# A change to a kernel

A Trainium2 kernel in raw Bass for eight cores. Each change is traced through the code before it is run; then its result is given, and at the end why.

## The inputs

From the reference program:

~~~python
D_MODEL = 1024
BATCH = 8
SEQ = 4096
DEPTH = 1
HEAD_DIM = 64
MIX_WIDTH = D_MODEL
ATT_WIDTH = MIX_WIDTH // 2
CONV_WIDTH = MIX_WIDTH - ATT_WIDTH
N_ATT_HEADS = ATT_WIDTH // HEAD_DIM
N_CONV_GROUPS = CONV_WIDTH // HEAD_DIM
N_GROUPS = N_ATT_HEADS + N_CONV_GROUPS
CONV_K = 3
D_FF = 256 * ((8 * D_MODEL // 3 + 255) // 256)
Q_BLOCK = 128
N_MOD = 9
EPS = 1e-6
IN_COLS = 3 * ATT_WIDTH + N_ATT_HEADS + 3 * CONV_WIDTH
def setup_inputs(seed: int = 0) -> dict:
    key = jax.random.key(seed)
    ks = jax.random.split(key, 20)
    f32 = jnp.float32
    D = D_MODEL
    def nrm(k, shape, fan_in):
        return jax.random.normal(k, shape, f32) * (fan_in ** -0.5)
    def gain(k, n):
        return 1.0 + 0.02 * jax.random.normal(k, (n,), f32)
    return {
        "x": jax.random.normal(ks[0], (BATCH, SEQ, D), f32),
        "c": jax.random.normal(ks[1], (BATCH, D), f32),
        "ada_w": nrm(ks[2], (D, N_MOD * D), D),
        "ada_b": 0.02 * jax.random.normal(ks[3], (N_MOD * D,), f32),
        "norm1_g": gain(ks[4], D),
        "ffn1_w_gate": nrm(ks[5], (D, D_FF), D),
        "ffn1_w_up": nrm(ks[6], (D, D_FF), D),
        "ffn1_w_down": nrm(ks[7], (D_FF, D), D_FF),
        "norm2_g": gain(ks[8], D),
        "w_in": nrm(ks[9], (D, IN_COLS), D),
        "forget_bias": 3.0 + 3.0 * jax.random.uniform(ks[10], (N_ATT_HEADS,), f32),
        "conv_w": nrm(ks[11], (CONV_K, CONV_WIDTH), CONV_K),
        "group_norm_g": gain(ks[12], MIX_WIDTH),
        "w_out": nrm(ks[13], (MIX_WIDTH, D), MIX_WIDTH),
        "norm3_g": gain(ks[14], D),
        "ffn2_w_gate": nrm(ks[15], (D, D_FF), D),
        "ffn2_w_up": nrm(ks[16], (D, D_FF), D),
        "ffn2_w_down": nrm(ks[17], (D_FF, D), D_FF),
        "final_g": gain(ks[18], D),
    }
~~~

## The kernel

This version passes the check below. Parts that the changes do not touch are left out, as marked.

~~~python
from contextlib import ExitStack
import numpy as np
import concourse.bass as bass
import concourse.mybir as mybir
from concourse.bass_utils import run_bass_kernel_spmd
F32 = mybir.dt.float32
BF16 = mybir.dt.bfloat16
AF = mybir.ActivationFunctionType
ALU = mybir.AluOpType
NB = 8
TB = 512
NFC = 22
EPS = 1e-6
NEG = -30000.0
FH = ((0, 12), (12, 10))
NSLOT = 5
NSLOT1 = 8
TAIL = 60
REST = 70
N_CONST = 19
IN_UNITS = [(0, 256), (256, 256), (512, 256), (768, 256), (1024, 256), (1280, 264),
            (1544, 256), (1800, 256), (2056, 256), (2312, 256), (2568, 256), (2824, 256)]
IN_ORDER = (4, 5, 0, 1, 2, 3, 8, 10, 6, 9, 11, 7)
class Eng:
    def __init__(self, e):
        self.e = e
        self.seen = {}
    def wait_ge(self, sem, n):
        if n > self.seen.get(id(sem), 0):
            self.e.wait_ge(sem, n)
            self.seen[id(sem)] = n
class Banks:
    def __init__(self, banks):
        self.banks = banks
        self.turn = {}
        self.until = {}
        self.bank = {}
        self.end = {}
    def next(self, ring):
        k = self.turn.get(ring, 0)
        self.turn[ring] = k + 1
        return ring[k % len(ring)]
    def take(self, name, b, sem, n):
        self.bank[name] = b
        before = self.until.get(b)
        self.until[b] = (sem, n)
        return before
    def close(self, name):
        self.end[name] = len(self.end) + 1
    def tile(self, name):
        return self.banks[self.bank[name]]
WIDE = (0, 1, 2, 3, 4, 5, 6, 7)
FRING = (6, 7)
EARLY = 4
FRING4 = (2, 6, 3, 7)
def build_program():
    nc = bass.Bass("TRN2", target_bir_lowering=False)
    def din(name, shape):
        return nc.dram_tensor(name, shape, F32, kind="ExternalInput")
# ... lines 60 to 72 left out
    out_d = nc.dram_tensor("outc", [NB, 128, 8 * TB], F32, kind="ExternalOutput")
    def dscr(name, shape, dt=BF16):
        return nc.dram_tensor(name, shape, dt, kind="Internal")
# ... lines 76 to 82 left out
    hm_d = dscr("hms", [NB, 128, 8 * TB])
    with ExitStack() as st:
        base = [nc.sbuf_base + (-nc.sbuf_base) % 64]
        def at(name, off, shape, dt):
            return nc.alloc_sbuf_tensor_at(name, shape, dt, offset=off)
        def room(nbytes):
            off = base[0]
            base[0] += nbytes + (-nbytes) % 32
            return off
        def sem(name):
            return st.enter_context(nc.semaphore(name))
# ... lines 94 to 96 left out
        KT = at("KT", o_arena, [128, 4, 8 * TB], BF16)
# ... lines 98 to 125 left out
        sq = [at(f"sq{k}", (o_sq if k < 4 else o_osb) + 1024 * (k % 4), [128, TB], BF16) for k in range(8)]
# ... lines 127 to 159 left out
        pbanks = [st.enter_context(nc.psum_tensor(f"pb{k}", [128, 512], F32)) for k in range(8)]
# ... lines 161 to 173 left out
        d_hms = [sem(f"d_hms{k}") for k in range(8)]
# ... lines 175 to 180 left out
        a_h1, a_h2, a_h3 = sem("a_h1"), sem("a_h2"), sem("a_h3")
        a_silu, a_th, a_csb, a_bsb, a_y1 = sem("a_silu"), sem("a_th"), sem("a_csb"), sem("a_bsb"), sem("a_y1")
        a_gsq, a_gln, a_grs, a_q, a_v = sem("a_gsq"), sem("a_gln"), sem("a_grs"), sem("a_q"), sem("a_v")
        a_gcs, a_gcl, a_gcr = sem("a_gcs"), sem("a_gcl"), sem("a_gcr")
# ... lines 185 to 189 left out
        v_yT, v_k, v_z, v_v, v_cum, v_g = sem("v_yT"), sem("v_k"), sem("v_z"), sem("v_v"), sem("v_cum"), sem("v_g")
        v_bias, v_po, v_out, v_f = sem("v_bias"), sem("v_po"), sem("v_out"), sem("v_f")
        G = Banks(pbanks)
# ... lines 193 to 198 left out
        def nkb_of(i):
            return 4 * i + 4
        def pair_steps(i):
            return [(pr, kb) for pr in range(4) for kb in range(nkb_of(i))]
        def step0(i):
            return sum(4 * nkb_of(j) for j in range(i))
        def norms_in_order():
            order = [("n1", 0), ("n1", 1), ("n1", 2)]
            for i in range(2, NB):
                order += [("n2", i - 1), ("n1", i + 1)]
            order.append(("n2", NB - 1))
            for i in range(1, NB):
                order.append(("n3", i - 1))
                if i < NB - 1:
                    order.append(("nf", i - 1))
            order += [("n3", NB - 1), ("nf", NB - 2), ("nf", NB - 1)]
            return order
        def ada_at(i, t):
            if i == 0:
                return range(32 + 16 * min(t, 11) // 11, 32 + 16 * min(t + 1, 11) // 11)
            if i == 1:
                return range(48 + 32 * t // NFC, 48 + 32 * (t + 1) // NFC)
            t += NFC * (i - 3)
            return range(80 + 64 * max(0, t) // 88, min(144, 80 + 64 * max(0, t + 1) // 88))
        def later(i, t, n):
            return (i + (t + n) // NFC, (t + n) % NFC)
        HALF_AT = {}
        LOAD_AT = {}
        for i_ in range(NB):
            for t_ in range(NFC):
                for k_ in ada_at(i_, t_):
                    if k_ % 8 == 7:
                        HALF_AT[later(i_, t_, 2 if i_ > 0 else 1)] = k_ // 8
                    if k_ % 2 == 1 and 24 <= k_ // 2 + 2 < 72:
                        LOAD_AT.setdefault(later(i_, t_, 1), []).append(k_ // 2 + 2)
        NORMS = norms_in_order()
        sq_before = {}
        for m, name in enumerate(NORMS):
            norm_no[name] = m
            sq_before[name] = 8 * m
        def tensor_program(e):
            pe = Eng(e)
            def open_group(name, sem, n, bank=None):
                before = G.take(name, G.next(WIDE) if bank is None else bank, sem, n)
                if before is not None:
                    pe.wait_ge(before[0], before[1])
                return G.tile(name)
            def close_group(mm, name):
                mm.then_inc(pe_done, 1)
                G.close(name)
            def unit(name):
                if name not in unit_no:
                    n = unit_no[name] = len(unit_no)
                    pe.wait_ge(d_ws[n % NSLOT], 16 * (n // NSLOT + 1))
                return wsl[unit_no[name] % NSLOT]
            def unit_used(name, group):
                unit_end[unit_no[name]] = G.end[group]
            def mod_half(n):
                v, hc = n // 2, n % 2
                pe.wait_ge(v_ada, 8 * n + 8)
                ps = open_group(("mod", v, hc), v_modc, n + 1)
                for f in range(4):
                    mm = e.matmul(ps[:, f:f + 1], mod_acc[n % 2][:, f * 128:(f + 1) * 128], ones_f[:, 0:1],
                                  start=True, stop=True)
                close_group(mm, ("mod", v, hc))
            def norm_stats(kind, i):
                m = norm_no[(kind, i)]
                ps = open_group((kind, i), a_ln, m + 1)
                for dc in range(8):
                    pe.wait_ge(a_sq, sq_before[(kind, i)] + dc + 1)
                    mm = e.matmul(ps[:], mean_b[:], sq[dc][:], start=(dc == 0), stop=(dc == 7))
                close_group(mm, (kind, i))
            def ffn1(i):
                for h, (f0, nf) in enumerate(FH):
                    for fc in range(f0, f0 + nf):
                        n = NFC * i + fc
                        for kind, W, sem in (("g1", W1g, a_silu), ("u1", W1u, v_act)):
                            if i == 0 and fc % 2 == 0:
                                pe.wait_ge(d_w1[fc + (kind == "u1")], 16)
                            ps = open_group((kind, i, fc), sem, n + 1)
                            for kc in range(8):
                                pe.wait_ge(a_h1, 8 * i + kc + 1)
                                mm = e.matmul(ps[:], W[:, fc, kc, :], hT[:, kc, :], start=(kc == 0), stop=(kc == 7))
                            close_group(mm, (kind, i, fc))
# ... lines 283 to 288 left out
                    for dc in range(8):
                        m = 16 * i + 8 * h + dc
                        ps = open_group(("d1", i, h, dc), v_dn1, m + 1)
                        if i == 0:
                            pe.wait_ge(d_wc1[dc], 16 * (h + 1))
                        else:
                            pe.wait_ge(d_ws1[dc], 16 * (2 * i + h - 1))
                        dv = wd1[m % NSLOT1][:, 0:nf * 128].rearrange("p (j d) -> p j d", j=nf)
                        for j in range(nf):
                            pe.wait_ge(v_act, NFC * i + f0 + j + 1)
                            mm = e.matmul(ps[:], dv[:, j, :], actT[:, j, :], start=(j == 0), stop=(j == nf - 1))
                        close_group(mm, ("d1", i, h, dc))
            def gn_conv(i, n):
                pe.wait_ge(a_gcs, 4 * i + n + 1)
                ps = open_group(("gc", i, n), a_gcl, 4 * i + n + 1, n % 2 if i <= EARLY else 2 * (n % 2))
                mm = e.matmul(ps[:], blk_b[:], sq[n % 2][:], start=True, stop=True)
                close_group(mm, ("gc", i, n))
            tile_no = [0]
            def in_proj(i):
                if i > 0:
                    pe.wait_ge(d_hml, 16 * i)
                v0v = unit(("in", i, 4))[:, 0:2048].rearrange("p (k f) -> p k f", k=8)
                v1v = unit(("in", i, 5))[:, 0:2112].rearrange("p (k f) -> p k f", k=8)
                for tt in range(4):
                    n = 4 * i + tt
                    for what, wv, nw, sem in (("v0", v0v, 256, a_v), ("v1", v1v, 264, v_v)):
                        ps = open_group((what, i, tt), sem, n + 1)
                        for kc in range(8):
                            if i == 0:
                                pe.wait_ge(a_h1, 8 * NB + kc + 1)
                            mm = e.matmul(ps[:, 0:nw], hT[:, kc, tt * 128:(tt + 1) * 128], wv[:, kc, :],
                                          start=(kc == 0), stop=(kc == 7))
# ... lines 321 to 323 left out
                for u in range(4):
# ... lines 325 to 339 left out
                    if u == 2:
                        pe.wait_ge(v_z, 3 * i + 3)
                        ps = open_group(("cum", i), v_cum, 2 * i + 2)
                        e.matmul(ps[:, 0:32], tri_f[:], sp_[:].rearrange("p a h -> p (a h)"), start=True, stop=True)
# ... lines 344 to 346 left out
                for cc in range(4):
                    for what, u0, sem in (("C", 8, a_csb), ("X", 10, v_u), ("B", 6, a_bsb)):
# ... lines 349 to 355 left out
                        unit_used(wname, (what, i, cc))
            def ffn2(i, rings):
                for h, (f0, nf) in enumerate(FH):
                    for j in range(nf):
                        fc = f0 + j
                        n = NFC * i + fc
                        for kind, sem in (("g2", v_sg), ("u2", v_act2)):
                            wname = (kind, i, fc // 2)
                            wv = unit(wname)[:, 0:2048].rearrange("p (k f) -> p k f", k=8)
                            ps = open_group((kind, i, fc), sem, n + 1, G.next(rings[-1]))
                            for kc in range(8):
                                pe.wait_ge(a_h3, 8 * i + kc + 1)
                                mm = e.matmul(ps[:], wv[:, kc, (fc % 2) * 128:(fc % 2 + 1) * 128], hF[:, kc, :],
                                              start=(kc == 0), stop=(kc == 7))
                                if kc == 7:
                                    close_group(mm, (kind, i, fc))
                                    unit_used(wname, (kind, i, fc))
                                yield (kind, i, fc) if kc == 7 else None
                    for dc in range(8):
                        wname = ("d2", i, h, dc)
                        dv = unit(wname)[:, 0:nf * 128].rearrange("p (j d) -> p j d", j=nf)
                        ps = open_group(("d2", i, h, dc), v_dn2, 16 * i + 8 * h + dc + 1, G.next(rings[-1]))
                        for j in range(nf):
                            pe.wait_ge(v_act2, NFC * i + f0 + j + 1)
                            mm = e.matmul(ps[:], dv[:, j, :], actT[:, j, :], start=(j == 0), stop=(j == nf - 1))
                            if j == nf - 1:
                                close_group(mm, ("d2", i, h, dc))
                                unit_used(wname, ("d2", i, h, dc))
                            yield ("d2", i, h, dc) if j == nf - 1 else None
            def attention(i):
                steps = pair_steps(i)
                nkb = nkb_of(i)
                rings = [FRING4 if i <= EARLY else FRING]
                fgen = ffn2(i - 1, rings) if i > 0 else iter(())
                done = [0]
                def fill(upto, key):
                    while done[0] < upto:
                        name = next(fgen)
                        done[0] += 1
                        if name is not None:
                            closed.setdefault(key, []).append(name)
                def qk(s):
                    pr, kb = steps[s]
                    dq = kb - 4 * i
                    n0 = max(0, dq) * 128
                    pe.wait_ge(a_q, 4 * i + pr + 1)
                    pe.wait_ge(v_k, 4 * (kb // 4) + pr + 1)
                    t = tile_no[0] % 2 if i > EARLY else 0
                    tile_no[0] += 1
                    both = []
                    for half in range(2):
                        ps = open_group(("s", i, s, half), a_p, 2 * (step0(i) + s) + half + 1, 2 * t + half)
                        both.append(ps)
                    for half in range(2):
                        b0 = 64 * half
                        mm = e.matmul(both[half][:, n0:TB], KT[b0:b0 + 64, pr, kb * 128:(kb + 1) * 128],
                                      qT[b0:b0 + 64, pr, n0:TB], start=True, stop=(dq < 0))
                        if dq < 0:
                            close_group(mm, ("s", i, s, half))
                    if dq >= 0:
                        for half in range(2):
                            mm = e.matmul(both[half][:, n0:n0 + 128], ident_b[:], mask_b[:], start=False, stop=True)
                            close_group(mm, ("s", i, s, half))
                def pv(s):
                    pr, kb = steps[s]
                    n0 = max(0, kb - 4 * i) * 128
                    for half in range(2):
                        k = 2 * (step0(i) + s) + half
                        if kb == 0:
                            open_group(("po", i, pr, half), v_po, 8 * i + 2 * pr + half + 1, 4 + half)
                        po = G.tile(("po", i, pr, half))
                        pe.wait_ge(a_v, 4 * i + 4)
                        pe.wait_ge(v_v, 4 * i + 4)
                        pe.wait_ge(p_ones, 1)
                        pe.wait_ge(a_p, k + 1)
                        c0 = 2 * half
                        mm = e.matmul(po[:, n0:TB], Vc[:, kb, pr, c0:c0 + 128], pt[(2 * s + half) % 6][:, n0:TB],
                                      start=(kb == 0), stop=(kb == nkb - 1))
                        if kb == nkb - 1:
                            close_group(mm, ("po", i, pr, half))
                def gn_att(pr):
                    pe.wait_ge(a_gsq, 8 * i + 2 * pr + 2)
                    t = tile_no[0] % 2 if i > EARLY else 0
                    tile_no[0] += 1
                    ps = open_group(("ga", i, pr), a_gln, 4 * i + pr + 1, 2 * t)
                    e.matmul(ps[:], wa_b[0:65, :], osq[0][0:65, :], start=True, stop=False)
                    mm = e.matmul(ps[:], wb_b[:], osq[1][:], start=False, stop=True)
                    close_group(mm, ("ga", i, pr))
                total = 528 - TAIL if i > 0 else 0
                if i == NB - 1:
                    total = 528 - TAIL - REST
                qk(0)
                for s in range(len(steps)):
                    if s + 1 < len(steps) and i > EARLY:
                        qk(s + 1)
                    fill(total * (2 * s + 1) // (2 * len(steps)), (i, s))
                    if s + 1 < len(steps) and i <= EARLY:
                        qk(s + 1)
                    pv(s)
                    fill(total * (2 * s + 2) // (2 * len(steps)), (i, s))
                    if s >= nkb and s % nkb == 2:
                        gn_att(s // nkb - 1)
                    if s == 3 or (s == 5 and i > 0):
                        gn_conv(i, s - 3)
                        gn_conv(i, s - 2)
                        if i == 0:
                            gn_conv(i, 2)
                            gn_conv(i, 3)
                last = len(steps)
                if i > 0:
                    fill(total + TAIL // 2, (i, last))
                gn_att(3)
                if i > 0:
                    fill(total + TAIL, (i, last))
                rings.append(WIDE)
                return fgen
            def out_proj(i):
                for dc in range(8):
                    wname = ("o", i, dc // 2)
                    wv = unit(wname)[:, 0:2048].rearrange("p (k f) -> p k f", k=8)
                    ps = open_group(("out", i, dc), v_out, 8 * i + dc + 1)
                    for n_, kc in enumerate((4, 5, 6, 7, 0, 1, 2, 3)):
                        pe.wait_ge(v_yT, 12 * i + (kc - 3 if kc >= 4 else 4 + 2 * kc + 2))
                        mm = e.matmul(ps[:], wv[:, kc, (dc % 2) * 128:(dc % 2 + 1) * 128], yT[:, kc, :],
                                      start=(n_ == 0), stop=(n_ == 7))
                    close_group(mm, ("out", i, dc))
                    unit_used(wname, ("out", i, dc))
                    if dc == 2 and 0 < i < NB - 1:
                        norm_stats("nf", i - 1)
            pe.wait_ge(p_const, N_CONST)
            norm_stats("n1", 0)
            for n in range(4):
                mod_half(n)
            for i in range(NB):
                ffn1(i)
            for i in range(NB):
# ... lines 492 to 505 left out
        def scalar_program(e):
            act = Eng(e)
            def group(name):
                act.wait_ge(pe_done, G.end[name])
                return G.tile(name)
            def square(kind, i, dc):
                name = (kind, i)
                if kind == "n1":
                    act.wait_ge(d_x[i % 2], 16 * (i // 2 + 1))
                    if i >= 3:
                        act.wait_ge(d_hms[dc], 16 * (i - 2))
                elif kind == "n2":
                    act.wait_ge(v_dn1, 16 * i + 8 + dc + 1)
                elif kind == "n3":
                    act.wait_ge(pe_done, G.end[("ga", i, 3)])
                    act.wait_ge(v_out, 8 * i + dc + 1)
                else:
                    act.wait_ge(pe_done, G.end[("ga", min(i + 1, NB - 1), 3)])
                    act.wait_ge(v_yT, 12 * min(i + 2, NB))
                    act.wait_ge(v_dn2, 16 * i + 8 + dc + 1)
                m = norm_no[name]
                if m > 0:
                    act.wait_ge(pe_done, G.end[NORMS[m - 1]])
                e.activation(sq[dc][:], xb[i % 2][:, dc, :], AF.Square).then_inc(a_sq, 1)
            def rstd(kind, i):
                m = norm_no[(kind, i)]
# ... lines 532 to 546 left out
            def h1(i):
                if i > 0:
                    act.wait_ge(pe_done, G.end[("u1", i - 1, NFC - 1)])
                for dc in range(8):
                    act.wait_ge(v_nm1, 8 * i + dc + 1)
                    c0 = dc if i < NB else 24 + dc
                    e.activation(hT[:, dc, :], nt[dc % 2][:], AF.Identity, bias=modc[:, c0:c0 + 1],
                                 scale=1.0).then_inc(a_h1, 1)
            def h2(i, dc):
                n = 8 * (i - 1) + dc
                act.wait_ge(v_nm2, n + 1)
                if i < NB - 1:
                    dst = sq[dc][:]
                else:
                    dst = h7[:, dc, :]
                e.activation(dst, nt[dc % 2][:], AF.Identity, bias=modc[:, 24 + dc:25 + dc],
                             scale=1.0).then_inc(a_h2, 1)
            def store_h2(i, dc):
                n = 8 * (i - 1) + dc
                act.wait_ge(a_h2, n + 1)
                e.dma_start(out=hm_d[i][:, dc * TB:(dc + 1) * TB], in_=sq[dc][:]).then_inc(d_hms[dc], 16)
            def h3(i, dc):
                act.wait_ge(v_nm3, 8 * i + dc + 1)
                if i == 0 and dc == 0:
                    act.wait_ge(d_hm7, 16)
                e.activation(hF[:, dc, :], nt[dc % 2][:], AF.Identity, bias=modc[:, 48 + dc:49 + dc],
                             scale=1.0).then_inc(a_h3, 1)
            def load_rows(i, t):
                for p in LOAD_AT.get((i, t), ()):
                    act.wait_ge(v_ada, 2 * p - 2)
                    e.dma_start(out=ada_late[p % 2][:], in_=ada_d[p // 8, p // 4 % 2, p % 4]).then_inc(d_adg[p % 2], 16)
            def ffn1(i):
                for fc in range(NFC):
# ... lines 580 to 583 left out
                    load_rows(i, fc)
                    if i > 1 and 1 <= fc <= 4:
                        square("n2", i - 1, 2 * fc - 2)
                        square("n2", i - 1, 2 * fc - 1)
                    if i > 1 and fc == 6:
                        rstd("n2", i - 1)
                    if i > 1 and 7 <= fc <= 10:
                        h2(i - 1, 2 * fc - 14)
                        h2(i - 1, 2 * fc - 13)
                    if i > 1 and 8 <= fc <= 11:
                        store_h2(i - 1, 2 * fc - 16)
                        store_h2(i - 1, 2 * fc - 15)
                    if 16 <= fc <= 19:
                        square("n1", i + 1, 2 * fc - 32)
                        square("n1", i + 1, 2 * fc - 31)
                rstd("n1", i + 1)
                h1(i + 1)
            gcr = [nt[0], nt[1], rs[0], rs[1]]
            def gc_square(i, n):
                act.wait_ge(v_cv, 4 * i + n + 1)
                if n >= 2:
                    act.wait_ge(pe_done, G.end[("gc", i, n - 2)])
                e.activation(sq[n % 2][:], gsrc[n][:], AF.Square).then_inc(a_gcs, 1)
            def gc_rstd(i, n0):
                if i == 0:
                    act.wait_ge(v_nm1, 8 * NB + 8)
# ... lines 610 to 613 left out
                for n in range(n0, n0 + 2):
                    ps = group(("gc", i, n))
                    e.activation(gcr[n][:], ps[:], AF.Ln, bias=EPS, scale=1.0).then_inc(a_gcl, 1)
                for n in range(n0, n0 + 2):
                    act.wait_ge(a_gcl, 4 * i + n + 1)
                    e.activation(gcr[n][:], gcr[n][:], AF.Exp, scale=-0.5).then_inc(a_gcr, 1)
            def gn_ln(i, pr):
                k = 4 * i + pr
                ps = group(("ga", i, pr))
                act.wait_ge(v_yT, 12 * i + (4 + 2 * pr if pr > 0 else 0))
                e.activation(gnr[:], ps[:], AF.Ln, bias=0.0, scale=1.0).then_inc(a_gln, 1)
                act.wait_ge(a_gln, k + 1)
                e.activation(gnr[:], gnr[:], AF.Exp, scale=-0.5).then_inc(a_grs, 1)
            def in_proj(i):
                kind, j = ("n2", NB - 1) if i == 0 else ("n3", i - 1)
                def norm_h(dc):
                    if i == 0:
                        h2(j, dc)
                    else:
                        h3(j, dc)
# ... lines 634 to 653 left out
                for cc in range(4):
# ... lines 655 to 662 left out
                    ps = group(("B", i, cc))
                    act.wait_ge(v_yT, 12 * i)
                    e.copy(gsrc[cc][:], ps[:]).then_inc(a_bsb, 1)
                    act.wait_ge(v_u, m + 1)
                    e.activation(y1[cc % 2][:], ubuf[cc % 2][:, 2:TB + 2], AF.Identity,
                                 scale=vecs[:, 48 + cc:49 + cc]).then_inc(a_y1, 1)
            def tanh(name):
                _, i, fc = name
                n = NFC * i + fc
                ps = group(name)
                act.wait_ge(v_sg, n - 1)
                e.activation(th[n % 2][:], ps[:], AF.Tanh, scale=0.5).then_inc(a_th, 1)
            def tanhs(key):
                for name in closed.get(key, ()):
                    if name[0] == "g2":
                        tanh(name)
            def ga_square(i, pr):
                act.wait_ge(v_po, 8 * i + 2 * pr + 2)
                if pr > 0:
                    act.wait_ge(pe_done, G.end[("ga", i, pr - 1)])
                else:
                    act.wait_ge(pe_done, G.end[("gc", i, 3)])
                e.activation(osq[0][0:65, :], osb[0][0:65, :], AF.Square).then_inc(a_gsq, 1)
                e.activation(osq[1][:], osb[1][:], AF.Square).then_inc(a_gsq, 1)
            def attention(i):
                steps = pair_steps(i)
                nkb = nkb_of(i)
                act.wait_ge(v_bias, i + 1)
                for s, (pr, kb) in enumerate(steps):
                    n0 = max(0, kb - 4 * i) * 128
                    if s == 0:
                        act.wait_ge(v_u, 4 * i + 4)
                    elif s <= 2:
                        act.wait_ge(v_cv, 4 * i + 2 + s)
                    for half in range(2):
                        k = 2 * (step0(i) + s) + half
                        h = 2 * pr + half
                        ps = group(("s", i, s, half))
                        e.activation(pt[(2 * s + half) % 6][:, n0:TB], ps[:, n0:TB], AF.Exp, bias=biasT[:, kb, h:h + 1],
                                     scale=0.125).then_inc(a_p, 1)
                    if s == 2:
                        gc_square(i, 0)
                        gc_square(i, 1)
                    if s == 4:
                        gc_rstd(i, 0)
                        gc_square(i, 2)
                        gc_square(i, 3)
                    if s == (4 if i == 0 else 6):
                        gc_rstd(i, 2)
                    if s >= nkb and s % nkb == 1:
                        ga_square(i, s // nkb - 1)
                    if s >= nkb and s % nkb == 3:
                        gn_ln(i, s // nkb - 1)
                    if s > 0:
                        tanhs((i, s - 1))
                tanhs((i, len(steps) - 1))
                ga_square(i, 3)
                tanhs((i, len(steps)))
                gn_ln(i, 3)
            def out_proj(i):
                if 0 < i < NB - 1:
                    for dc in range(8):
                        square("nf", i - 1, dc)
                    rstd("nf", i - 1)
                for dc in range(8):
                    square("n3", i, dc)
# ... lines 729 to 754 left out
        def vector_program(e):
            dve = Eng(e)
            def group(name):
                dve.wait_ge(pe_done, G.end[name])
                return G.tile(name)
# ... lines 760 to 799 left out
            def mod_derive(l):
                e.scalar_tensor_tensor(acol[:, l * 8:(l + 1) * 8], modc[:, (3 * l + 1) * 8:(3 * l + 2) * 8], 1.0,
                                       vecs[:, l * 8:(l + 1) * 8], ALU.add, ALU.mult).then_inc(v_mods, 1)
            def mod_gate(l):
                e.tensor_scalar(gcol[:, l * 8:(l + 1) * 8], modc[:, (3 * l + 2) * 8:(3 * l + 3) * 8],
                                (0.5, 1.0, 0.25)[l], None, ALU.mult).then_inc(v_mods, 1)
# ... lines 806 to 818 left out
            def nt_free(kind, i):
                if kind == "n1":
                    dve.wait_ge(a_h1, 8 * i + 8)
                elif kind == "n2":
                    dve.wait_ge(a_h2, 8 * i)
                else:
                    dve.wait_ge(a_h3, 8 * i + 8)
            def ada_hook(i, t):
                for k in ada_at(i, t):
                    ada_row(k)
                if (i, t) in HALF_AT:
                    mod_half(HALF_AT[(i, t)])
# ... lines 831 to 863 left out
            def gc_scale(i, n):
                dve.wait_ge(a_gcr, 4 * i + n + 1)
                e.scalar_tensor_tensor(yT[:, 4 + n, :], gsrc[n][:], vecs[:, 36 + n:37 + n], gcr[n][:],
                                       ALU.mult, ALU.mult).then_inc(v_yT, 1)
            def final_scale(i, dc):
                dve.wait_ge(a_rs, norm_no[("nf", i)] + 1)
                e.scalar_tensor_tensor(xb[i % 2][:, dc, :], xb[i % 2][:, dc, :], vecs[:, 24 + dc:25 + dc],
                                       rs[1][:], ALU.mult, ALU.mult).then_inc(v_fx, 1)
            def in_proj(i):
# ... lines 873 to 891 left out
                if i > 0:
                    dve.wait_ge(v_mods, 5)
                    dve.wait_ge(v_yT, 12 * i)
                for dc in range(8):
                    nm("n2" if i == 0 else "n3", NB - 1 if i == 0 else i - 1, dc)
# ... lines 897 to 913 left out
                e.scalar_tensor_tensor(biasT[:, 0:nkb, :], mid2[:, None, :].broadcast_to([128, nkb, 8]), -0.5,
                                       Gall[:, 0:nkb, :], ALU.mult, ALU.add).then_inc(v_bias, 1)
                e.tensor_tensor(fval[:], fval[:], mid2[:, None, :].broadcast_to([128, 4, 8]),
                                ALU.subtract).then_inc(v_g, 1)
# ... lines 918 to 945 left out
            def ffn2_part(key):
                for name in closed.get(key, ()):
                    i = name[1]
                    ps = group(name)
                    if name[0] == "g2":
                        n = NFC * i + name[2]
                        dve.wait_ge(a_th, n + 1)
                        e.scalar_tensor_tensor(sg2[n % 2][:], th[n % 2][:], 1.0, ps[:],
                                               ALU.add, ALU.mult).then_inc(v_sg, 1)
                    elif name[0] == "u2":
                        n = NFC * i + name[2]
                        f0 = 0 if name[2] < 12 else 12
                        dve.wait_ge(v_sg, n + 1)
                        if name[2] == 12:
                            dve.wait_ge(pe_done, G.end[("d2", i, 0, 7)])
                        e.tensor_tensor(actT[:, name[2] - f0, :], ps[:], sg2[n % 2][:],
                                        ALU.mult).then_inc(v_act2, 1)
                    else:
                        _, i, h, dc = name
                        dve.wait_ge(v_mods, 6)
                        if h == 1:
                            dve.wait_ge(v_dn2, 16 * i + dc + 1)
                        e.scalar_tensor_tensor(xb[i % 2][:, dc, :], ps[:], gcol[:, 16 + dc:17 + dc],
                                               xb[i % 2][:, dc, :], ALU.mult, ALU.add).then_inc(v_dn2, 1)
            def po_copy(i, pr):
                if pr > 0:
                    dve.wait_ge(a_gsq, 8 * i + 2 * pr)
                    dve.wait_ge(v_yT, 12 * i + 4 + 2 * pr)
                dve.wait_ge(a_f, i + 1)
                for half, np_ in ((0, 65), (1, 128)):
                    h = 2 * pr + half
                    ps = group(("po", i, pr, half))
                    e.tensor_tensor(osb[half][0:np_, :].rearrange("p (a t) -> p a t", a=4),
                                    ps[0:np_, :].rearrange("p (a t) -> p a t", a=4),
                                    fsc[0:np_, :, h][:, :, None].broadcast_to([np_, 4, 128]),
                                    ALU.mult).then_inc(v_po, 1)
            def ga_scale(i, pr):
                dve.wait_ge(a_grs, 4 * i + pr + 1)
                dve.wait_ge(v_po, 8 * i + 2 * pr + 2)
                for half in range(2):
                    b0 = 64 * half
                    e.scalar_tensor_tensor(yT[b0:b0 + 64, pr, :], osb[half][b0:b0 + 64, :],
                                           vecs[b0:b0 + 64, 32 + pr:33 + pr], gnr[b0:b0 + 64, :],
                                           ALU.mult, ALU.mult).then_inc(v_yT, 1)
            def attention(i):
                steps = pair_steps(i)
                nkb = nkb_of(i)
                for s in range(len(steps)):
                    if s >= nkb and s % nkb == 0:
                        po_copy(i, s // nkb - 1)
                    ffn2_part((i, s))
                    if s == 4 or (s == 6 and i > 0):
                        gc_scale(i, s - 4)
                        gc_scale(i, s - 3)
                        if i == 0:
                            gc_scale(i, 2)
                            gc_scale(i, 3)
                    if s >= nkb and s % nkb == 3:
                        ga_scale(i, s // nkb - 1)
                po_copy(i, 3)
                ffn2_part((i, len(steps)))
                ga_scale(i, 3)
            def out_proj(i):
                dve.wait_ge(v_mods, 4)
                if i > 0:
                    dve.wait_ge(d_x1l[i % 2], 16 * ((i + 1) // 2))
                for dc in range(8):
                    ps = group(("out", i, dc))
                    e.scalar_tensor_tensor(xb[i % 2][:, dc, :], ps[:], gcol[:, 8 + dc:9 + dc],
                                           xb[i % 2][:, dc, :], ALU.mult, ALU.add).then_inc(v_out, 1)
                    if 0 < i < NB - 1 and dc >= 4:
                        final_scale(i - 1, 2 * dc - 8)
                        final_scale(i - 1, 2 * dc - 7)
# ... lines 1019 to 1037 left out
            nt_free("n3", NB - 2)
            dve.wait_ge(v_yT, 12 * NB)
            for dc in range(8):
                nm("n3", NB - 1, dc)
# ... lines 1042 to 1052 left out
            def converted(source):
                c = conv_no[source]
                sp.wait_ge(d_conv[c % 8], 16 * (c // 8 + 1))
            def load_d1(i, h):
                nf = FH[h][1]
                for dc in range(8):
                    m = 16 * i + 8 * h + dc
                    sp.wait_ge(pe_done, G.end[("d1", (m - 8) // 16, (m - 8) // 8 % 2, dc)])
                    sp.wait_ge(d_s1s[dc], 16 * (h + 1))
                    e.dma_start(out=wd1[dc][:, 0:nf * 128],
                                in_=s1d[h * 8 + dc][:, 0:nf * 128]).then_inc(d_ws1[dc], 16)
            def keep_d1(h):
                nf = FH[h][1]
                for dc in range(8):
                    sp.wait_ge(d_wc1[dc], 16 * (h + 1))
                    e.dma_start(out=s1d[h * 8 + dc][:, 0:nf * 128],
                                in_=wd1[dc][:, 0:nf * 128]).then_inc(d_s1s[dc], 16)
            def load(name, src, ncol, source):
                n = unit_no[name]
                if n >= NSLOT:
                    sp.wait_ge(pe_done, unit_end[n - NSLOT])
                elif n < 4:
                    sp.wait_ge(pe_done, G.end[("d1", NB - 1, 1, min(4, (4224 * (n + 1) - 1) // 3072))])
                else:
                    sp.wait_ge(v_modc, 18)
                converted(source)
                e.dma_start(out=wsl[n % NSLOT][:, 0:ncol], in_=src).then_inc(d_ws[n % NSLOT], 16)
            def load_ada(v):
                for p in range(8 * v, 8 * v + 8):
                    if v < 2:
                        if p >= 5:
                            sp.wait_ge(v_ada, 2 * p - 8)
                        e.dma_start(out=ada_early[p % 5][:], in_=ada_d[v, p // 4 % 2, p % 4]).then_inc(d_ada[p % 5], 16)
                    else:
                        sp.wait_ge(v_ada, max(32, 2 * p - 2))
                        e.dma_start(out=ada_late[p % 2][:], in_=ada_d[v, p // 4 % 2, p % 4]).then_inc(d_adl[p % 2], 16)
            def load_x(i):
                if i >= 2:
                    sp.wait_ge(d_x1s[i % 2], 16 * (i // 2))
                if i >= 3:
                    sp.wait_ge(v_nm2, 8 * (i - 2))
                src = x_d[i] if i < NB else x1_d[0]
                e.dma_start(out=xb[i % 2][:].rearrange("p a t -> p (a t)"), in_=src).then_inc(d_x[i % 2], 16)
            def store_x1(i):
                sp.wait_ge(v_dn1, 16 * i + 16)
                e.dma_start(out=x1_d[i], in_=xb[i % 2][:].rearrange("p a t -> p (a t)")).then_inc(d_x1s[i % 2], 16)
# ... lines 1099 to 1128 left out
        def gpsimd_program(e):
            gp = Eng(e)
            count = [0]
            def const(op):
                op.then_inc(p_const, 1)
                count[0] += 1
                gp.wait_ge(p_const, count[0])
            def load_w1(u):
                src = w1g_d if u % 2 == 0 else w1u_d
                W = W1g if u % 2 == 0 else W1u
                k = u // 2
                e.dma_start(out=W[:, 2 * k:2 * k + 2, :, :].rearrange("p a k f -> p (a k f)"),
                            in_=src[k]).then_inc(d_w1[u], 16)
# ... lines 1142 to 1165 left out
            def cast_d1(h):
                nf = FH[h][1]
                for dc in range(8):
                    if h == 1:
                        gp.wait_ge(pe_done, G.end[("d1", 0, 0, dc)])
                        gp.wait_ge(d_s1s[dc], 16)
                    elif dc >= 5:
                        gp.wait_ge(v_ada, 32)
                    e.dma_start(out=wd1[dc][:, 0:nf * 128],
                                in_=w1d_d[h * 8 + dc][:, 0:nf * 128]).then_inc(d_wc1[dc], 16)
            def conv(name, out_ap, in_ap):
                c = conv_no[name] = len(conv_no)
                if c >= 8:
                    gp.wait_ge(d_conv[c % 8], 16 * (c // 8))
                e.dma_start(out=out_ap, in_=in_ap).then_inc(d_conv[c % 8], 16)
            todo = [(("in", u), sin[u][:, 0:8 * IN_UNITS[u][1]], win_d[u][:, 0:8 * IN_UNITS[u][1]]) for u in IN_ORDER]
            todo += [(("o", u), sout[u], wout_d[u]) for u in range(4)]
            for h, (f0, nf) in enumerate(FH):
                for u in range(f0 // 2, (f0 + nf) // 2):
                    todo += [(("g2", u), s2g[u], w2g_d[u]), (("u2", u), s2u[u], w2u_d[u])]
                for k in range(8 * h, 8 * h + 8):
                    todo.append((("d2", k), s2d[k][:, 0:nf * 128], w2d_d[k][:, 0:nf * 128]))
            gp.wait_ge(v_ada, 28)
            for u in range(12):
                load_w1(u)
            cast_d1(0)
            for u in range(12, 22):
                load_w1(u)
            cast_d1(1)
            for c, (name, out_ap, in_ap) in enumerate(todo):
                t = 2 * NFC + 128 * c // len(todo)
                gp.wait_ge(pe_done, G.end[("u1", t // NFC, t % NFC)])
                conv(name, out_ap, in_ap)
            gp.wait_ge(pe_done, G.end[("u1", NB - 1, NFC - 1)])
            e.memset(Vc[:, :, :, 64:66], 1.0).then_inc(p_ones, 1)
            def load_h(i):
                gp.wait_ge(pe_done, G.end[("B", i - 1, 3)])
                if i < NB - 1:
                    for dc in range(8):
                        gp.wait_ge(d_hms[dc], 16 * i)
                else:
                    gp.wait_ge(d_hm7, 16)
                e.dma_start(out=hT[:].rearrange("p a t -> p (a t)"), in_=hm_d[i]).then_inc(d_hml, 16)
            def load_x1(i):
                if i == 1:
                    gp.wait_ge(d_x1s[1], 16 * (NB // 2))
                    gp.wait_ge(v_nm2, 8 * (NB - 1))
                else:
                    gp.wait_ge(d_out[i % 2], 16 * (i // 2))
                e.dma_start(out=xb[i % 2][:].rearrange("p a t -> p (a t)"), in_=x1_d[i]).then_inc(d_x1l[i % 2], 16)
            def store_out(i):
                gp.wait_ge(v_fx, 8 * i + 8)
                e.dma_start(out=out_d[i], in_=xb[i % 2][:].rearrange("p a t -> p (a t)")).then_inc(d_out[i % 2], 16)
            gp.wait_ge(a_h2, 8 * (NB - 1))
            e.dma_start(out=hm_d[NB - 1], in_=h7[:].rearrange("p a t -> p (a t)")).then_inc(d_hm7, 16)
            load_x1(1)
            for i in range(NB):
# ... lines 1223 to 1228 left out
            for dc in range(8):
                gp.wait_ge(v_fx, 8 * (NB - 1) + dc + 1)
                e.dma_start(out=out_d[NB - 1][:, dc * TB:(dc + 1) * TB], in_=xb[(NB - 1) % 2][:, dc, :]).then_inc(d_out[1], 16)
            gp.wait_ge(d_out[0], 16 * (NB // 2))
            gp.wait_ge(d_out[1], 16 * (NB // 2 - 1 + 8))
        with nc.Block() as block:
            block.tensor(tensor_program)
# ... lines 1236 to 1240 left out
_CACHE = {}
def _col(v):
    return np.ascontiguousarray(np.asarray(v, np.float32).reshape(-1, 128).T)
def _units(w, first, ncol):
    return w[:, first:first + ncol].reshape(8, 128, ncol).transpose(1, 0, 2).reshape(128, 8 * ncol)
def _ffn_resident(w):
    return np.ascontiguousarray(w.reshape(8, 128, 11, 2, 128).transpose(2, 1, 3, 0, 4).reshape(11, 128, 2048))
def _down(w):
    out = np.zeros((16, 128, 1536), np.float32)
    for h, (f0, nf) in enumerate(FH):
        for dc in range(8):
            t = w[f0 * 128:(f0 + nf) * 128, dc * 128:(dc + 1) * 128].reshape(nf, 128, 128)
            out[h * 8 + dc, :, 0:nf * 128] = t.transpose(1, 0, 2).reshape(128, nf * 128)
    return out
# ... lines 1255 to 1296 left out
~~~

## The check

Each version is built for the chip and then run in the instruction-level simulator with its race detector on. The run must end, and the outputs must be finite and agree with the reference within bounds. A version can fail by a data race, a semaphore race, a deadlock, NaN or inf, wrong values, a read of memory that it has not written, or a refusal by the build. The simulator fills memory that was never written with NaN and refuses most reads of bytes that still belong to an earlier tile.

## Change 1, to the kernel above

~~~diff
--- before.py
+++ after.py
@@ -231,6 +231,9 @@
                         HALF_AT[later(i_, t_, 2 if i_ > 0 else 1)] = k_ // 8
                     if k_ % 2 == 1 and 24 <= k_ // 2 + 2 < 72:
                         LOAD_AT.setdefault(later(i_, t_, 1), []).append(k_ // 2 + 2)
+        KORDER = (4, 5, 6, 7, 0, 1, 2, 3)
+        YT_AT = [6, 8, 10, 12, 1, 2, 3, 4]
+        NLATE = 7
         NORMS = norms_in_order()
         sq_before = {}
         for m, name in enumerate(NORMS):
@@ -300,7 +303,7 @@
                         close_group(mm, ("d1", i, h, dc))
             def gn_conv(i, n):
                 pe.wait_ge(a_gcs, 4 * i + n + 1)
-                ps = open_group(("gc", i, n), a_gcl, 4 * i + n + 1, n % 2 if i <= EARLY else 2 * (n % 2))
+                ps = open_group(("gc", i, n), a_gcl, 4 * i + n + 1, n % 2 if 1 <= i <= EARLY else 2 * (n % 2))
                 mm = e.matmul(ps[:], blk_b[:], sq[n % 2][:], start=True, stop=True)
                 close_group(mm, ("gc", i, n))
             tile_no = [0]
@@ -385,7 +388,7 @@
             def attention(i):
                 steps = pair_steps(i)
                 nkb = nkb_of(i)
-                rings = [FRING4 if i <= EARLY else FRING]
+                rings = [FRING4 if 1 <= i <= EARLY else FRING]
                 fgen = ffn2(i - 1, rings) if i > 0 else iter(())
                 done = [0]
                 def fill(upto, key):
@@ -400,7 +403,7 @@
                     n0 = max(0, dq) * 128
                     pe.wait_ge(a_q, 4 * i + pr + 1)
                     pe.wait_ge(v_k, 4 * (kb // 4) + pr + 1)
-                    t = tile_no[0] % 2 if i > EARLY else 0
+                    t = 0 if 1 <= i <= EARLY else tile_no[0] % 2
                     tile_no[0] += 1
                     both = []
                     for half in range(2):
@@ -435,7 +438,7 @@
                             close_group(mm, ("po", i, pr, half))
                 def gn_att(pr):
                     pe.wait_ge(a_gsq, 8 * i + 2 * pr + 2)
-                    t = tile_no[0] % 2 if i > EARLY else 0
+                    t = 0 if 1 <= i <= EARLY else tile_no[0] % 2
                     tile_no[0] += 1
                     ps = open_group(("ga", i, pr), a_gln, 4 * i + pr + 1, 2 * t)
                     e.matmul(ps[:], wa_b[0:65, :], osq[0][0:65, :], start=True, stop=False)
@@ -446,10 +449,10 @@
                     total = 528 - TAIL - REST
                 qk(0)
                 for s in range(len(steps)):
-                    if s + 1 < len(steps) and i > EARLY:
+                    if s + 1 < len(steps) and not 1 <= i <= EARLY:
                         qk(s + 1)
                     fill(total * (2 * s + 1) // (2 * len(steps)), (i, s))
-                    if s + 1 < len(steps) and i <= EARLY:
+                    if s + 1 < len(steps) and 1 <= i <= EARLY:
                         qk(s + 1)
                     pv(s)
                     fill(total * (2 * s + 2) // (2 * len(steps)), (i, s))
@@ -470,16 +473,25 @@
                 rings.append(WIDE)
                 return fgen
             def out_proj(i):
-                for dc in range(8):
+                def part(dc, n0, n1):
                     wname = ("o", i, dc // 2)
                     wv = unit(wname)[:, 0:2048].rearrange("p (k f) -> p k f", k=8)
-                    ps = open_group(("out", i, dc), v_out, 8 * i + dc + 1)
-                    for n_, kc in enumerate((4, 5, 6, 7, 0, 1, 2, 3)):
-                        pe.wait_ge(v_yT, 12 * i + (kc - 3 if kc >= 4 else 4 + 2 * kc + 2))
+                    if n0 == 0:
+                        open_group(("out", i, dc), v_out, 8 * i + dc + 1)
+                    ps = G.tile(("out", i, dc))
+                    for n_ in range(n0, n1):
+                        kc = KORDER[n_]
+                        pe.wait_ge(v_yT, 12 * i + YT_AT[kc])
                         mm = e.matmul(ps[:], wv[:, kc, (dc % 2) * 128:(dc % 2 + 1) * 128], yT[:, kc, :],
                                       start=(n_ == 0), stop=(n_ == 7))
-                    close_group(mm, ("out", i, dc))
-                    unit_used(wname, ("out", i, dc))
+                    if n1 == 8:
+                        close_group(mm, ("out", i, dc))
+                        unit_used(wname, ("out", i, dc))
+                for dc in range(8):
+                    if dc == 0:
+                        for d in range(4):
+                            part(d, 0, NLATE)
+                    part(dc, NLATE if dc < 4 else 0, 8)
                     if dc == 2 and 0 < i < NB - 1:
                         norm_stats("nf", i - 1)
             pe.wait_ge(p_const, N_CONST)
@@ -561,10 +573,6 @@
                     dst = h7[:, dc, :]
                 e.activation(dst, nt[dc % 2][:], AF.Identity, bias=modc[:, 24 + dc:25 + dc],
                              scale=1.0).then_inc(a_h2, 1)
-            def store_h2(i, dc):
-                n = 8 * (i - 1) + dc
-                act.wait_ge(a_h2, n + 1)
-                e.dma_start(out=hm_d[i][:, dc * TB:(dc + 1) * TB], in_=sq[dc][:]).then_inc(d_hms[dc], 16)
             def h3(i, dc):
                 act.wait_ge(v_nm3, 8 * i + dc + 1)
                 if i == 0 and dc == 0:
@@ -590,9 +598,6 @@
                     if i > 1 and 7 <= fc <= 10:
                         h2(i - 1, 2 * fc - 14)
                         h2(i - 1, 2 * fc - 13)
-                    if i > 1 and 8 <= fc <= 11:
-                        store_h2(i - 1, 2 * fc - 16)
-                        store_h2(i - 1, 2 * fc - 15)
                     if 16 <= fc <= 19:
                         square("n1", i + 1, 2 * fc - 32)
                         square("n1", i + 1, 2 * fc - 31)
@@ -991,8 +996,8 @@
                 steps = pair_steps(i)
                 nkb = nkb_of(i)
                 for s in range(len(steps)):
-                    if s >= nkb and s % nkb == 0:
-                        po_copy(i, s // nkb - 1)
+                    if s % nkb == nkb - 1:
+                        po_copy(i, s // nkb)
                     ffn2_part((i, s))
                     if s == 4 or (s == 6 and i > 0):
                         gc_scale(i, s - 4)
@@ -1002,7 +1007,6 @@
                             gc_scale(i, 3)
                     if s >= nkb and s % nkb == 3:
                         ga_scale(i, s // nkb - 1)
-                po_copy(i, 3)
                 ffn2_part((i, len(steps)))
                 ga_scale(i, 3)
             def out_proj(i):
@@ -1192,10 +1196,19 @@
             for u in range(12, 22):
                 load_w1(u)
             cast_d1(1)
+            def store_h2(i):
+                for dc in range(8):
+                    gp.wait_ge(a_h2, 8 * (i - 1) + dc + 1)
+                    e.dma_start(out=hm_d[i][:, dc * TB:(dc + 1) * TB], in_=sq[dc][:]).then_inc(d_hms[dc], 16)
+            stored = 1
             for c, (name, out_ap, in_ap) in enumerate(todo):
                 t = 2 * NFC + 128 * c // len(todo)
+                while stored < NB - 1 and t >= NFC * (stored + 1) + 9:
+                    store_h2(stored)
+                    stored += 1
                 gp.wait_ge(pe_done, G.end[("u1", t // NFC, t % NFC)])
                 conv(name, out_ap, in_ap)
+            assert stored == NB - 1
             gp.wait_ge(pe_done, G.end[("u1", NB - 1, NFC - 1)])
             e.memset(Vc[:, :, :, 64:66], 1.0).then_inc(p_ones, 1)
             def load_h(i):
~~~

### Trace

1. The diff, hunk by hunk.
 - New constants `KORDER`, `YT_AT`, `NLATE = 7`.
 - `gn_conv`, `rings`, `qk`, `gn_att` and the `qk(s + 1)` position: block i = 0 moves from the EARLY layout (tile 0 only) to the alternating layout. PSUM banks 0 to 3, semaphores a_p, a_gcl, a_gln.
 - PE `out_proj`: groups dc 0..3 are opened together and their last product is deferred. WIDE banks, v_yT, slots `wsl`, pe_done.
 - `store_h2` leaves the scalar queue for gpsimd: sq, hm_d, d_hms, a_h2.
 - DVE `attention`: `po_copy(pr)` moves from s = (pr+1)*nkb to s = pr*nkb + nkb-1, and the trailing `po_copy(i, 3)` goes. osb, po banks 4 and 5, v_po, v_yT, a_gsq.

2. Constants. Old waits were kc-3 for kc >= 4, so 1, 2, 3, 4, and 4+2kc+2 otherwise, so 6, 8, 10, 12. `YT_AT = [6, 8, 10, 12, 1, 2, 3, 4]` indexed by kc gives the same. KORDER equals the old tuple. Closed.

3. Block 0 layout, score tiles. i = 0 has nkb = 4 and 16 steps. qk(0) takes t = 0 (banks 0, 1), qk(1) t = 1 (banks 2, 3), up to qk(4) with t = 0, issued in trip s = 3 before pv(3). Each `open_group` waits on the bank's last reader. gn_conv(0) takes bank 0 after s = 4 half 0 is exponentiated; gn_conv(1) takes bank 2 after s = 3. Does ACT reach those exponentials first? It does: exp of s = 3 and 4 precede `gc_rstd(i, 0)` at s == 4, and qk(4) is already issued. gn_conv(2) and (3) wait for a_gcs 3 and 4, given at ACT s == 4 after gc_rstd(0), and for a_gcl 1 and 2 on the banks. qk(5) wants bank 2 after a_gcl 4, which gc_rstd(2) gives at the same ACT trip. No cycle.

4. Block 0, gn_att. At s = 6, qk(7) is issued (tile_no 7, t = 1), then gn_att(0) takes t = 0, bank 0, after a_p of s = 6. At s = 7, qk(8) has tile_no 9, t = 1, and waits for s = 7's exponentials, whose scores are issued. gn_att(0) itself waits a_gsq 2, given by ga_square(0) at ACT s = 5, which wants v_po 2. That comes from po_copy(0), now at DVE s = 3, after pv(3). Reachable so far.

5. out_proj on PE. For dc 0..3, seven products each go into four successive WIDE banks, all different, then the eighth (kc = 3) closes dc 0, 1, 2, then nf, then dc 3. `start` is only at n_ == 0. Can one group's start clear another's bits? The Trainium skill's PSUM page says a first_mm clears its own 2 KiB bank on the quadrants written; the groups are in separate banks, so no. Closing order out0, out1, out2, nf, out3 is unchanged, so pe_done numbering stays. Units o0 and o1 are both held among five slots, and their numbering order o0, o1, o2, o3 is unchanged. Nothing here looks cyclic.

6. store_h2 on gpsimd. len(todo) = 12+4+22+16 = 54; t = 44 + 128c//54. Store 1 precedes the conv at t >= 53: c = 4 gives t = 53, after the wait on t = 51 at c = 3. The last, stored = 6, needs t >= 163; t reaches 44 + 125 = 169, so the assert holds. The a_h2 wait (8(i-1)+dc+1) travelled with the DMA. Overwriting sq: `square("n1", i)` waits d_hms[dc] for 16*(i-2). For n1 3 that is 16, the store of block 1, in ffn1(2) at fc 16. The store is queued behind u1 fc 7 of that block and does not depend on work from fc 16 on. Closed.

7. po_copy moved, for i >= 1. nkb = 8 at i = 1: po_copy(1) is at s = 15, ga_scale(0) at s = 11. Its guard `v_yT >= 12*i + 4 + 2*pr` is met by s = 11. po_copy now precedes `ffn2_part((i, s))`; could PE's fill before pv(s) need a bank that part frees? i = 1 fills 468 over 64 half trips, about 7.3 matmuls, at most one group of 8 closing, on a ring of four; the reused bank was closed in an earlier trip. The last block's two-bank ring fills even less, 398 over 256 half trips. No cycle seen here.

8. po_copy moved, for i = 0. nkb = 4, so `s % nkb == nkb - 1` and `s % nkb == 3` name the same trips. DVE by hand:
 - s = 3: po_copy(0), pr = 0, no v_yT wait; v_po goes to 2.
 - s = 4: gc_scale 0..3; v_yT goes to 4.
 - s = 5, 6: nothing in the printed loop, as block 0 has no ffn2 parts.
 - s = 7: the top of the trip calls po_copy(0, 1), which runs `dve.wait_ge(v_yT, 12 * i + 4 + 2 * pr)`, a wait for 6.
 
 Who raises v_yT from 4 to 6? Only `ga_scale(0, 0)`, two increments, called at `if s >= nkb and s % nkb == 3`, which is s = 7, further down the same trip on the same engine.

9. Can anything skip that wait? `Eng.wait_ge` drops it only if a value of at least 6 was waited for earlier on v_yT. At block 0 the in_proj waits on v_yT are under `if i > 0`, and the printed increments are gc_scale and ga_scale alone. Before the change po_copy(1) came at s = 8, after ga_scale at s = 7. Now DVE stands before the increments it waits for. The Trainium skill's PSUM page calls the VectorE queue strict FIFO, so the later ga_scale cannot overtake.

10. What follows: v_po stays at 2. PE's pv(8) opens po for pr = 2 on bank 4, whose previous occupant (pr = 1) is freed at v_po 3, so PE stops; ACT's ga_square(1) at s = 9 stops too. out_proj of block 0 waits for v_yT and never completes.

11. Weighing. The layout, split out_proj and moved stores close on printed waits. The self-wait of step 8 is certain on every schedule, in the first attention block, and nothing found earlier fails. DVE's part of the driver is left out, but block 0's attention must run to fill yT. The forecast is a hang at DVE s = 7 of block 0.

Verdict before the run: it deadlocks (chance of passing: 2 in 100).

### Result

The version deadlocked.

~~~text
DeadlockException: Deadlock detected!
simulate(): machine quiescent with 5 timeline(s) still parked — deadlock:
  Core 0: DVE waits for an instruction of its own.
  Core 0: DVE is stuck at I-24402 (EventSemaphore, just before kernel.py:983): v_yT (Sem233) is 4 and must be >= 6. DVE I-24409 (TensorScalarPtr, kernel.py:992) would add 1, but comes 7 instructions after this wait, on the same engine; 91 more instructions would add to it.
  Core 0: PE is stuck at I-5808 (EventSemaphore, just before kernel.py:435): v_po (Sem240) is 2 and must be >= 3. DVE I-24404 (TensorTensor, kernel.py:983) would add 1, but comes 2 instructions after I-24402, where DVE is stuck; 61 more instructions would add to it.
  Core 0: ACT is stuck at I-18872 (EventSemaphore, just before kernel.py:690): v_po (Sem240) is 2 and must be >= 4. DVE I-24404 (TensorTensor, kernel.py:983) would add 1, but comes 2 instructions after I-24402, where DVE is stuck; 61 more instructions would add to it.
  Core 0: SP is stuck at I-28055 (EventSemaphore, just before kernel.py:1083): pe_done (Sem189) is 572 and must be >= 593. PE I-5816 (Matmult, kernel.py:420) would add 1, but comes 8 instructions after I-5808, where PE is stuck; 2013 more instructions would add to it.
  Core 0: PL is stuck at I-27552 (EventSemaphore, just after kernel.py:1221): pe_done (Sem189) is 572 and must be >= 629. PE I-5816 (Matmult, kernel.py:420) would add 1, but comes 8 instructions after I-5808, where PE is stuck; 2013 more instructions would add to it.
~~~

## Trying a fix

Step 8 found this: in trip s = 7 of block 0, `po_copy(0, 1)` waits for v_yT >= 6 while it is 4, ahead of `ga_scale(0, 0)`. That is DVE's wait I-24402 before its own I-24409. The repair tried puts `ga_scale` first within a trip.

~~~diff
--- before.py
+++ after.py
@@ -997,4 +997,6 @@
                 nkb = nkb_of(i)
                 for s in range(len(steps)):
+                    if s >= nkb and s % nkb == 3:
+                        ga_scale(i, s // nkb - 1)
                     if s % nkb == nkb - 1:
                         po_copy(i, s // nkb)
@@ -1006,6 +1008,4 @@
                             gc_scale(i, 2)
                             gc_scale(i, 3)
-                    if s >= nkb and s % nkb == 3:
-                        ga_scale(i, s // nkb - 1)
                 ffn2_part((i, len(steps)))
                 ga_scale(i, 3)
~~~

In block 0 each `ga_scale` now raises v_yT to 6, 8 and 10 before the `po_copy` that waits for it. Its a_grs needs only ACT's same trip, before any tanh. In later blocks `ga_scale` precedes `ffn2_part((i, s))`, but every group closed in trip s - 1 has been served already, so no cycle shows. The split out_proj and the moved stores could still hide a fault behind left-out lines, a small risk. Chance of passing: 89 in 100.

The patched version passed the check.

The run confirms that `ga_scale` ahead of `po_copy` clears block 0 and that nothing behind it fails; the patched version was not run on a chip. The patch cures the order, drops no wait and keeps the early `po_copy` in all blocks. For i > 0, `ffn2_part((i, s))` at s >= nkb with s % nkb == 3 now stands behind the a_grs wait.

## Why change 1 failed

The rule that decides the case: an engine's later instruction cannot pass its own earlier wait, as the message itself shows. The Trainium skill's PSUM page calls the VectorE queue strict FIFO, so a chip would hang as well (not run). Before the change, `po_copy` stood one trip later, after `ga_scale` even in block 0. For i > 0, nkb is at least 8, and `ga_scale` comes at least four trips before the next `po_copy`.

The trace in hindsight. The forecast was right. Step 8 decided it. Step 9 closed the escape through a skipped wait; it rested partly on the left-out lines of in_proj, and the run, in which DVE did stop at that wait, settles the doubt. Step 10's stops of PE and ACT match the message. No second fault was named, and none showed after the repair. The patched version keeps the moved `store_h2`, the split `out_proj` and the new block 0 layout, which bears out the closings of steps 3 to 6 in the simulator. It also keeps the early `po_copy` in every block, which bears out step 7. The last sentence of step 10 is false: PE stops in `pv(8)`, so `out_proj` of block 0 is never reached and does not itself wait.

To carry over. When a call carrying a wait is moved earlier in an in-order engine's loop, run the smallest block by hand and check that the same engine's increments for that wait still come before it, especially where two modulus tests can pick the same trip.
